# A change to a kernel

A Trainium2 kernel in Tile for eight cores. Each change is traced through the code before it is run; then its result is given, and at the end why.

## The inputs

From the reference program:

~~~python
D_MODEL = 1024
BATCH = 1
SEQ = 512
DEPTH = 1
HEAD_DIM = 64
A_HEADS = 8
A_WIDTH = A_HEADS * HEAD_DIM
DECAY_LORA = 64
ICLR_LORA = 64
GATE_LORA = 160
GN_EPS = 64e-5
B_HEADS = 8
B_WIDTH = B_HEADS * HEAD_DIM
MOBA_BLOCK = 256
MOBA_TOP_K = 3
MOBA_Q_CHUNK = 16
FFN_HIDDEN = ((8 * D_MODEL // 3 + 255) // 256) * 256
RMS_EPS = 1e-6
SHIFT_WIDTH = 3 * A_WIDTH + DECAY_LORA + ICLR_LORA + GATE_LORA
PROJ_WIDTH = SHIFT_WIDTH + 3 * B_WIDTH + 2 * D_MODEL
kernel_name = "hybrid_rwkv7_moba_gated_block"
_drawn_inputs = setup_float32
def setup_float32(seed: int = 0) -> dict:
    key = jax.random.key(0)
    ks = jax.random.split(key, 22)
    L = DEPTH
    f32 = jnp.float32
    def nrm(k, shape, scale):
        return jax.random.normal(k, shape, f32) * scale
    return {
        "x": nrm(ks[0], (BATCH, SEQ, D_MODEL), 1.0),
        "norm_mix_g": 1.0 + nrm(ks[1], (L, D_MODEL), 0.02),
        "w_in": nrm(ks[2], (L, D_MODEL, PROJ_WIDTH), D_MODEL ** -0.5),
        "mu_shift": jax.random.uniform(ks[3], (L, SHIFT_WIDTH), f32),
        "w0": jax.random.uniform(ks[4], (L, A_WIDTH), f32, -6.0, 0.0),
        "w_decay_up": nrm(ks[5], (L, DECAY_LORA, A_WIDTH), 0.5 * DECAY_LORA ** -0.5),
        "a0": nrm(ks[6], (L, A_WIDTH), 0.5),
        "w_iclr_up": nrm(ks[7], (L, ICLR_LORA, A_WIDTH), ICLR_LORA ** -0.5),
        "w_gate_up": nrm(ks[8], (L, GATE_LORA, A_WIDTH), GATE_LORA ** -0.5),
        "k_k": 0.85 + nrm(ks[9], (L, A_WIDTH), 0.05),
        "k_a": 1.0 + nrm(ks[10], (L, A_WIDTH), 0.05),
        "r_k": nrm(ks[11], (L, A_HEADS, HEAD_DIM), 0.1),
        "ln_x_w": 1.0 + nrm(ks[12], (L, A_WIDTH), 0.02),
        "ln_x_b": nrm(ks[13], (L, A_WIDTH), 0.02),
        "w_up_a": nrm(ks[14], (L, A_WIDTH, D_MODEL), A_WIDTH ** -0.5),
        "w_up_b": nrm(ks[15], (L, B_WIDTH, D_MODEL), B_WIDTH ** -0.5),
        "w_o": nrm(ks[16], (L, D_MODEL, D_MODEL), D_MODEL ** -0.5),
        "norm_ffn_g": 1.0 + nrm(ks[17], (L, D_MODEL), 0.02),
        "w_ffn_in": nrm(ks[18], (L, D_MODEL, 2 * FFN_HIDDEN), D_MODEL ** -0.5),
        "w_ffn_out": nrm(ks[19], (L, FFN_HIDDEN, D_MODEL), FFN_HIDDEN ** -0.5),
        "norm_final_g": 1.0 + nrm(ks[20], (D_MODEL,), 0.02),
    }
def setup_float32(seed=0):
    import zlib
    import numpy as np
    out = dict(_drawn_inputs(seed))
    spreads = {}
    factors = {'norm_mix_g': 3.801,
     'w_decay_up': 7.212,
     'k_k': 27.079,
     'k_a': 3.041,
     'ln_x_w': 61.998,
     'ln_x_b': 59.278,
     'norm_ffn_g': 11.659,
     'norm_final_g': 8.763}
    for name, (base, spread) in spreads.items():
        noise = np.random.default_rng([zlib.crc32(name.encode()), seed]).standard_normal(out[name].shape)
        drawn = base * np.exp(spread * noise) if base else spread * noise
        out[name] = __import__('jax').numpy.asarray(drawn.astype(out[name].dtype))
    for name, factor in factors.items():
        out[name] = (out[name] * factor).astype(out[name].dtype)
    return out
def setup_inputs():
    return {k: jnp.asarray(v).astype(jnp.bfloat16) for k, v in setup_float32(0).items()}
~~~

## The kernel

This version passes the check below. Parts that the changes do not touch are left out, as marked.

~~~python
import contextlib
import ml_dtypes
import numpy as np
import concourse.bass as bass
from concourse import mybir
BF = mybir.dt.bfloat16
F = mybir.dt.float32
ALU = mybir.AluOpType
ACT = mybir.ActivationFunctionType
KAPPA = 0.5 * float(np.exp(-0.5))
GROUPS = [list(range(8))]
def input_shard_spec():
    eight = ("core_a", "core_b", "hbm")
    spec = {"x": (None, eight, None), "w_ffn_out": (None, eight, None), "r_k": (None, eight, None)}
    for n in ("w0", "a0", "k_k", "k_a", "ln_x_w", "ln_x_b"):
        spec[n] = (None, eight)
    for n in ("w_decay_up", "w_iclr_up"):
        spec[n] = (None, None, eight)
    return spec
def _consts():
    p = np.arange(128)
    c = {}
    c["ident"] = np.eye(128)
    same = (p[:, None] // 64) == (p[None, :] // 64)
    s, t = p[:, None], p[None, :]
    sc, t6 = p[:, None] % 64, np.arange(64)[None, :]
    tt, ss = p[:, None] % 32, np.arange(32)[None, :]
    lv = []
    for b in (1, 2, 4, 8, 16):
        lv.append((tt // (2 * b) == ss // (2 * b)) & (tt % (2 * b) >= b) & (ss % (2 * b) < b))
    lev1T = (tt // 2 == ss // 2) & (ss % 2 >= 1) & (tt % 2 < 1)
    c["lev01"] = np.concatenate([lv[0], lev1T], 1)
    c["lev"] = np.concatenate(lv[1:], 1)
    c["i32"] = tt == ss
    c["mMD"] = np.concatenate([sc < t6, sc <= t6], 1)
    c["mLE"] = np.concatenate([(sc < 32) & (t6 >= 32), sc <= t6], 1)
    c["neg_qk"] = np.where(p[None, :] > p[:, None], -1e20, 0.0)
    c["neg_kq"] = np.where(p[:, None] > p[None, :], -1e20, 0.0)
    sm = np.zeros((128, 2, 32))
    for k in range(2):
        for q in range(128):
            sm[q, k, k * 16 + q % 16] = 1.0
    c["sumM"] = sm.reshape(128, 64)
    cols, off = {}, 0
    for k, v in c.items():
        cols[k] = (off, v.shape[1])
        off += v.shape[1]
    arr = np.concatenate([np.asarray(v, np.float32) for v in c.values()], 1).astype(ml_dtypes.bfloat16)
    return arr, cols
def kernel(tc, ins, outs):
    nc = tc.nc
    out = outs[0]
    pid = nc.sync.partition_id()
    with contextlib.ExitStack() as st:
# ... lines 55 to 57 left out
        def S(shape, dt=BF, name=None, tag=None, bufs=1):
            cnt[0] += 1
            nm = f"{name or 's'}_{cnt[0]}"
            return sb.tile(shape, dt, name=nm, tag=tag or nm, bufs=bufs)
        BUFS = {"pj": 3, "ch": 4, "tp": 1}
        def PM(tag, shape=(128, 512), dt=F):
            cnt[0] += 1
            return pp.tile(list(shape), dt, name=f"{tag}_{cnt[0]}", tag=tag, bufs=BUFS[tag])
        sync, act, dve, pe, pool = nc.sync, nc.scalar, nc.vector, nc.tensor, nc.gpsimd
        mm = pe.matmul
        def load(dst, src, **kw):
            sync.dma_start(out=dst, in_=src, **kw)
        def colv(ap):
            return ap.rearrange("(p o) -> p o", o=1)
# ... lines 72 to 77 left out
        def C(k):
            o, n = ccol[k]
            return cst[:, o : o + n]
        ident = C("ident")
# ... lines 82 to 84 left out
        w_in = ins["w_in"][0].rearrange("(k p) c -> p k c", p=128)
        def cols(base, n=64):
            return w_in[:, :, bass.ds(pid * n + base, n)]
        wl = S([128, 8, 128], name="wl")
# ... lines 89 to 93 left out
        prf = S([128, 12], F, name="prf")
        pool.memset(prm[:], 0.0)
        mu = ins["mu_shift"][0]
        load(prm[0:64, 0:3], mu[0:1536].rearrange("(a h c) -> h c a", a=3, h=8)[bass.ds(pid, 1)].rearrange("h c a -> (h c) a"), allow_slow_non_contiguous=True)
        load(prm[:, 8:9], colv(mu[1536:1664]))
        for j, n in enumerate(("w0", "a0", "k_k", "k_a")):
            pool.dma_start(out=prm[0:64, 3 + j : 4 + j], in_=colv(ins[n][0]))
        wda = S([128, 64], name="wda")
        load(wda[0:64], ins["w_decay_up"][0])
# ... lines 103 to 106 left out
        dve.memset(dz[:, 0:256], 0.0)
        pool.memset(dz[:, 256:512], 0.0)
        wm = PM("pj")
        def warm(n, cols_=512):
            for _ in range(n):
                mm(wm[:, 0:cols_], dz[:, 0:128], dz[:, 0:cols_], start=True, stop=True)
        warm(7)
        halfneg = S([128, 4], F, name="halfneg")
        pool.memset(halfneg[:], -0.5)
        KA = S([128, 512], name="KA")
        QA = S([128, 512], name="QA")
        mugd = S([128, 2], name="mugd")
        c21 = S([128, 2], F, name="c21")
        rmask = S([128, 256], BF, name="rmask")
        dve.memset(rmask[:], 1.0)
        dve.memset(rmask[:].rearrange("p (c t) -> p c t", t=64)[:, :, 0:1], 0.0)
        dve.memset(KA[64:128, :], 0.0)
        dve.memset(KA[64:65, :], 1.0)
        dve.memset(QA[64:128, :], 0.0)
        dve.memset(QA[96:98, :], 1.0)
        pool.memset(mugd[:], 0.0)
        pool.memset(c21[64:128, :], -0.5)
        Pt = [S([128, 4, 65], BF, name="Pt") for _ in range(2)]
        VB = [S([128, 2, 65], BF, name="VB") for _ in range(2)]
# ... lines 131 to 133 left out
        hT = S([128, 9, 512], name="hT", tag="hT")
# ... lines 135 to 159 left out
        def exchange(dst, src, **pat):
            with tc.collective(replica_groups=GROUPS, shared_outs=[dst], sems=1) as cc:
                (recv,) = cc.sems
                inc = cc.remote_dma_broadcast_einops(dst, src, remote_sem=recv, **pat)
                cc.wait_inc(recv, inc, acquire=[dst])
        exchange(hT[:, 1:9], hTo[:].rearrange("p k t -> p (k t)"), repeat="R p f -> S p R f")
        hTv = hT[:, 1:9].rearrange("p r (k t) -> p k r t", t=64)
        scr = S([1, 8], name="scr")
        pairf = S([128, 128], F, name="pairf")
        pa_ = np.arange(128)
        pairnp = ((pa_[:, None] % 32 == pa_[None, :] % 32) & (pa_[:, None] // 64 == pa_[None, :] // 64)).astype(np.float32)
        pdram = nc.inline_tensor(pairnp, name="pairs")
        load(scr[:], hTo[0:1, 0, 0:8])
        wvv = S([128, 8, 128], name="wvv")
        wqk = S([128, 8, 128], name="wqk")
        load(wvv[:, :, 0:64], cols(1024))
        load(wvv[:, :, 64:128], cols(2848))
        lo = ccol["neg_qk"][0]
        load(cst[:, 128:lo], cdram[:, 128:lo])
        load(wqk[:, :, 0:64], cols(1824))
        load(wqk[:, :, 64:128], cols(2336))
        load(cst[:, lo:], cdram[:, lo:])
        hpv = S([128, 8], name="hpv")
        load(hpv[:], hT[:, bass.ds(pid, 1), :].rearrange("p o (k t) -> p (o k) t", t=64)[:, :, 63], allow_slow_non_contiguous=True)
        pos = np.arange(512)
        al = np.zeros((8, 2, 512), np.float32)
# ... lines 186 to 193 left out
        lnb = S([128, 64], name="lnb")
# ... lines 195 to 225 left out
        for p_ in range(2):
            for h in range(2):
                o = 64 * p_ + 32 * h
                load(gf[o : o + 32, :], ins["norm_final_g"][512 * h : 512 * h + 512].partition_broadcast(32))
        dve.tensor_copy(prf[:], prm[:])
        dve.tensor_copy(prf[64:128, 3:6], prf[0:64, 3:6])
        dve.tensor_copy(prf[64:128, 1:2], prf[0:64, 0:1])
        om = S([128, 12], F, name="om")
        dve.tensor_scalar(om[:], prf[:], -1.0, 1.0, ALU.mult, ALU.add)
        hb = S([128, 2], F, name="hb")
        dve.tensor_scalar(hb[:], prf[:, 3:5], 0.5, None, ALU.mult)
        dve.tensor_scalar(c21[0:64, 0:1], prf[0:64, 6:7], 0.5, None, ALU.mult)
        dve.tensor_scalar(c21[0:64, 1:2], prf[0:64, 6:7], -0.5, 1.0, ALU.mult, ALU.add)
        def proj(ps, w, lohi=(0, 512)):
            r0, r1 = lohi[0] // 64, lohi[1] // 64
            for k in range(8):
                mm(ps[:].rearrange("p (r t) -> p r t", t=64), w[:, k, :], hTv[:, k, r0:r1], start=k == 0, stop=k == 7)
        HS = [(0, 0, 256), (1, 256, 512)]
        H_ = lambda shape, dt, nm: [S(shape, dt, name=nm) for _ in range(2)]
        wa, kr, vv = H_([128, 256], BF, "wa"), H_([128, 256], BF, "kr"), H_([128, 256], BF, "vv")
        twd, thw, tha = H_([64, 256], BF, "twd"), H_([128, 256], F, "thw"), H_([128, 256], BF, "tha")
        cs, kkf, sq = H_([128, 256], F, "cs"), H_([128, 256], BF, "kkf"), H_([64, 256], BF, "sq")
        fac, kb, IP = H_([128, 256], BF, "fac"), H_([128, 256], BF, "kb"), H_([128, 256], BF, "IP")
        kn, KB, KBh = H_([128, 256], BF, "kn"), H_([128, 256], BF, "KB"), H_([128, 256], BF, "KBh")
        ssb, inv = H_([128, 2], F, "ssb"), H_([128, 2], F, "inv")
        AR = H_([128, 2, 2, 128], BF, "AR")
        DG = H_([64, 4, 64], BF, "DG")
        tsw, tsk, tsv = H_([128, 256], F, "tsw"), H_([128, 256], F, "tsk"), H_([128, 256], F, "tsv")
        psw, psk, psv, pwa, pss, pbk = ([None] * 2 for _ in range(6))
        c4 = lambda ap: ap.rearrange("p (c t) -> p c t", t=64)
        i4v = lambda ap: ap.rearrange("p (i c t) -> p i c t", i=2, c=2)
        P4 = lambda n: Pt[n][:].rearrange("p (i c) t -> p i c t", c=2)
        AR5 = lambda n: AR[n][:].rearrange("p i a (c t) -> p i a c t", c=2)
        def half(n):
            return (256 * n, 256 * n + 256)
        def projw(n):
            psw[n] = PM("pj", (128, 256))
            proj(psw[n], wl, half(n))
        def projk(n):
            psk[n] = PM("pj", (128, 256))
            proj(psk[n], wkr, half(n))
        def t_(dst, ps, j, n):
            act.activation(dst[n][:], ps[n][:], ACT.Copy, scale=om[:, j : j + 1])
        def sh_(o, t, ps, j, n):
            dve.scalar_tensor_tensor(o[n][:, 1:256], ps[n][:, 0:255], prf[:, j : j + 1], t[n][:, 1:256], ALU.mult, ALU.add)
            if n == 0:
                dve.tensor_copy(o[0][:, 0:1], t[0][:, 0:1])
            else:
                dve.scalar_tensor_tensor(o[1][:, 0:1], ps[0][:, 255:256], prf[:, j : j + 1], t[1][:, 0:1], ALU.mult, ALU.add)
        def twd_(n):
            act.activation(twd[n][:], wa[n][0:64, :], ACT.Tanh)
        def pwa_(n):
            pwa[n] = [PM("ch", (128, 256)) for _ in range(2)]
            for j, (lw, rh) in enumerate(((wda[0:64], twd[n][:]), (wda[64:128], wa[n][64:128, :]))):
                for o in (0, 64):
                    mm(pwa[n][j][o : o + 64, :], lw, rh, start=True, stop=True, skip_group_check=True)
        def th_(dst, n, j):
            act.activation(dst[n][:], pwa[n][j][:], ACT.Tanh, scale=0.5, bias=hb[:, j : j + 1])
        def kkl(n):
            dve.tensor_scalar(kkf[n][0:64], kr[n][0:64], prf[0:64, 5:6], None, ALU.mult)
            dve.tensor_tensor(sq[n][:], kkf[n][0:64], kkf[n][0:64], ALU.mult)
        def kku(n):
            act.activation(kkf[n][64:128], kr[n][0:64], ACT.Copy, scale=prf[0:64, 5:6])
        def ssq_(n):
            pss[n] = PM("ch", (128, 2))
            for i in range(2):
                mm(pss[n][:, i : i + 1], sq[n][:, 128 * i : 128 * i + 128], onec[0:64, :], start=i == 0, stop=True, skip_group_check=True)
        def ssb_(n):
            dve.tensor_scalar(ssb[n][:], pss[n][:], 1e-24, None, ALU.max)
            pool.tensor_tensor(inv[n][:], ssb[n][:], halfneg[:, 0:2], ALU.pow)
        def plus1(n):
            dve.tensor_scalar(thw[n][:], thw[n][:], 1.0, None, ALU.add)
        def scan_(n):
            dve.tensor_tensor_scan(cs[n][:], rmask[:], thw[n][:], 0.0, ALU.mult, ALU.add)
        def fac_(n):
            pool.tensor_scalar(fac[n][:], tha[n][:], c21[:, 0:1], c21[:, 1:2], ALU.mult, ALU.add)
        def exps(n):
            act.activation(Pt[n][:, :, 1:65], c4(cs[n][:]), ACT.Exp, scale=-KAPPA)
            act.activation(IP[n][:], cs[n][:], ACT.Exp, scale=KAPPA)
        def bc_(n):
            pbk[n] = PM("ch", (128, 256))
            for i in range(2):
                mm(pbk[n][:, 128 * i : 128 * i + 128], inv[n][:, i : i + 1].to_broadcast([128, 128]), identf[:], start=i == 0, stop=True, skip_group_check=True)
        def knAB(n):
            dve.tensor_tensor(kn[n][:], pbk[n][:], kkf[n][:], ALU.mult)
            dve.tensor_tensor(kb[n][0:64], kr[n][0:64], fac[n][0:64], ALU.mult)
            dve.tensor_tensor(AR5(n)[:, :, 0], i4v(kn[n][:]), P4(n)[:, :, :, 0:64], ALU.mult)
            dve.tensor_tensor(kb[n][64:128], kn[n][64:128], fac[n][64:128], ALU.mult)
            dve.tensor_tensor(KB[n][0:64], kb[n][0:64], IP[n][0:64], ALU.mult)
            dve.tensor_tensor(KB[n][64:128], kb[n][64:128], IP[n][64:128], ALU.mult)
        def projv(n, ks):
            if ks[0] == 0:
                psv[n] = PM("pj", (128, 256))
            for k in ks:
                mm(psv[n][:].rearrange("p (r t) -> p r t", t=64), wvv[:, k, :], hTv[:, k, 4 * n : 4 * n + 4], start=k == 0, stop=k == 7)
        psq = []
        def projq(ks):
            if ks[0] == 0:
                psq.append(PM("pj"))
            for k in ks:
                mm(psq[0][:].rearrange("p (r t) -> p r t", t=64), wqk[:, k, :], hTv[:, k], start=k == 0, stop=k == 7)
        R = lambda a_, b_: list(range(a_, b_))
        projw(0)
        t_(tsw, psw, 8, 0)
        sh_(wa, tsw, psw, 8, 0)
        projw(1)
        t_(tsw, psw, 8, 1)
        twd_(0)
        sh_(wa, tsw, psw, 8, 1)
        projk(0)
        pwa_(0)
        t_(tsk, psk, 1, 0)
        sh_(kr, tsk, psk, 1, 0)
        th_(thw, 0, 0)
        projk(1)
        twd_(1)
        pwa_(1)
        th_(tha, 0, 1)
        kkl(0)
        plus1(0)
        t_(tsk, psk, 1, 1)
        th_(thw, 1, 0)
        projv(0, R(0, 3))
        ssq_(0)
        scan_(0)
        ssb_(0)
        fac_(0)
        kku(0)
        sh_(kr, tsk, psk, 1, 1)
        projv(0, R(3, 8))
        projv(1, R(0, 4))
        plus1(1)
        kkl(1)
        exps(0)
        ssq_(1)
        projv(1, R(4, 8))
        bc_(0)
        scan_(1)
        ssb_(1)
        th_(tha, 1, 1)
        fac_(1)
        kku(1)
        t_(tsv, psv, 2, 0)
        exps(1)
        t_(tsv, psv, 2, 1)
        sh_(vv, tsv, psv, 2, 0)
        projq(R(0, 4))
        knAB(0)
        bc_(1)
        knAB(1)
        L01, Lb, XX = [None] * 2, [None] * 2, [None] * 2
        MD, LE = H_([128, 2, 2, 64], BF, "MD"), H_([128, 2, 2, 64], BF, "LE")
        G, KBt, Vt = H_([128, 2, 128], BF, "G"), H_([128, 2, 128], BF, "KBt"), H_([128, 2, 64], BF, "Vt")
        lev = C("lev").rearrange("p (b s) -> p b s", b=4)
        mk = lambda k: C(k).unsqueeze(1).to_broadcast([128, 2, 128])
        def lmat(n):
            pL = PM("ch", (128, 2, 2, 32))
            for a in range(2):
                for i in range(2):
                    for q in range(4):
                        ts = slice(32 * q, 32 * q + 32)
                        tok = slice(128 * i + 32 * q, 128 * i + 32 * q + 32)
                        x_, y_ = AR[n][64:128, i, 0, ts], KB[n][64:128, tok]
                        mm(pL[ts, a, i, :], x_ if a == 0 else y_, y_ if a == 0 else x_, start=(i == 0 and a == 0), stop=True, skip_group_check=True)
            L01[n] = S([128, 2, 2, 32], name="L01")
            dve.tensor_tensor(L01[n][:], pL[:], C("lev01").rearrange("p (a s) -> p a s", a=2).unsqueeze(2).to_broadcast([128, 2, 2, 32]), ALU.mult)
            XX[n] = S([128, 2, 2, 32], name="XX")
            dve.tensor_tensor(XX[n][:].rearrange("p a i s -> p (a i) s"), L01[n][:].rearrange("p a i s -> p (a i) s"), C("i32").unsqueeze(1).to_broadcast([128, 4, 32]), ALU.add)
            Lb[n] = S([128, 4, 2, 32], name="Lb")
            dve.tensor_tensor(Lb[n][:], pL[:, 0].unsqueeze(1).to_broadcast([128, 4, 2, 32]), lev.unsqueeze(2).to_broadcast([128, 4, 2, 32]), ALU.mult)
        WTs = [None] * 2
        def lw(n, b):
            pW = PM("ch", (128, 2, 32))
            for i in range(2):
                for q in range(4):
                    ts = slice(32 * q, 32 * q + 32)
                    mm(pW[ts, i, :], Lb[n][ts, b, i, :], XX[n][ts, 1, i, :], start=i == 0, stop=True, tile_position=(32 * q, 32 * q), skip_group_check=True)
            WTs[n] = S([128, 2, 32], name="WT")
            act.copy(WTs[n][:], pW[:])
        def lx(n, b):
            WT = WTs[n]
            pX = PM("ch", (128, 2, 2, 32))
            for i in range(2):
                for q in range(4):
                    ts = slice(32 * q, 32 * q + 32)
                    mm(pX[ts, 0, i, :], WT[ts, i, :], XX[n][ts, 0, i, :], start=i == 0, stop=True, tile_position=(32 * q, 32 * q), skip_group_check=True)
                    mm(pX[ts, 1, i, :], XX[n][ts, 0, i, :], WT[ts, i, :], start=False, stop=True, tile_position=(32 * q, 32 * q), skip_group_check=True)
            XN = S([128, 2, 2, 32], name="XN")
            dve.tensor_tensor(XN[:], pX[:], XX[n][:], ALU.add)
            XX[n] = XN
        CK = [(slice(0, 64), 0), (slice(64, 128), 1)]
        def mats(n, hp):
            p_ = PM("ch", (128, 2, 2, 64))
            first = True
            for i in range(2):
                for cs_, c in CK:
                    tok = slice(128 * i + 64 * c, 128 * i + 64 * c + 64)
                    mm(p_[cs_, i], KB[n][hp : hp + 64, tok], AR[n][hp : hp + 64, i, :, cs_], start=i == 0, stop=True, skip_group_check=True)
            dst, m = (MD, "mMD") if hp == 0 else (LE, "mLE")
            dve.tensor_tensor(dst[n][:].rearrange("p i a t -> p i (a t)"), p_[:].rearrange("p i a t -> p i (a t)"), mk(m), ALU.mult)
        def aT_(n):
            p_ = PM("tp", (128, 2, 64), BF)
            for i in range(2):
                pe.transpose(p_[:, i, :], AR[n][0:64, i, 0, :], ident[0:64, 0:64])
            act.copy(G[n][:, :, 0:64], p_[:])
        def kbT_(n):
            p_ = PM("tp", (128, 2, 128), BF)
            for i in range(2):
                pe.transpose(p_[:, i, :], KBh[n][:, 128 * i : 128 * i + 128], ident)
            act.copy(KBt[n][:], p_[:])
        def vT_(n):
            p_ = PM("tp", (128, 2, 128), BF)
            for i in range(2):
                pe.transpose(p_[:, i, :], vv[n][:, 128 * i : 128 * i + 128], ident)
            act.copy(Vt[n][:], p_[:, :, 0:64])
            act.copy(VB[n][:, :, 0:64], p_[:, :, 64:128])
        def mv_(n):
            p_ = PM("ch", (128, 2, 64))
            for i in range(2):
                for cs_, c in CK:
                    mm(p_[cs_, i, :], MD[n][cs_, i, 0, :], Vt[n][cs_, i, :], start=i == 0, stop=True, skip_group_check=True)
            act.copy(G[n][:, :, 64:128], p_[:])
        def scaleR(n):
            for hp in (0, 64):
                dve.tensor_tensor(AR5(n)[hp : hp + 64, :, 1], i4v(kr[n][64:128, :]), P4(n)[64:128, :, :, 1:65], ALU.mult)
        def scaleP(n):
            pool.tensor_tensor(c4(KBh[n][:]), c4(KB[n][:]), Pt[n][:, :, 64:65].to_broadcast([128, 4, 64]), ALU.mult)
            pool.tensor_tensor(DG[n][:], ident[0:64, 0:64].unsqueeze(1).to_broadcast([64, 4, 64]), Pt[n][0:64, :, 64:65].to_broadcast([64, 4, 64]), ALU.mult)
        def applyX(n, rhs):
            pz = PM("ch", (128, 2, 128))
            for i in range(2):
                for q in range(4):
                    ts = slice(32 * q, 32 * q + 32)
                    mm(pz[ts, i, :], XX[n][ts, 1, i, :], rhs[ts, i, :], start=i == 0, stop=True, tile_position=(32 * q, 32 * q), skip_group_check=True)
            return pz
        Z0, G2, Z = H_([128, 2, 128], BF, "Z0"), H_([128, 2, 128], BF, "G2"), H_([128, 2, 128], BF, "Z")
        FT, H, GT = H_([64, 2, 2, 64], BF, "FT"), H_([64, 2, 2, 64], F, "H"), H_([64, 2, 128], BF, "GT")
        pY = [None] * 2
        def z0(n):
            pz = applyX(n, G[n])
            act.copy(Z0[n][:], pz[:])
        def g2_(n):
            pg = PM("ch", (128, 2, 128))
            for i in range(2):
                for cs_, c in CK:
                    mm(pg[cs_, i, :], LE[n][cs_, i, 0, :], Z0[n][cs_, i, :], start=i == 0, stop=True, skip_group_check=True)
            dve.tensor_tensor(G2[n][:], pg[:], G[n][:], ALU.add)
        def z1(n):
            pz = applyX(n, G2[n])
            act.copy(Z[n][:], pz[:])
        def trans(n):
            p2 = [PM("ch", (64, 2, 2, 64)) for _ in range(2)]
            for h in range(2):
                p_ = p2[h]
                rs = slice(64 * h, 64 * h + 64)
                for i in range(2):
                    mm(p_[:, 0, i, :], Z[n][rs, i, 0:64], KBt[n][rs, i, 64:128], start=i == 0, stop=True, skip_group_check=True)
                for i in range(2):
                    mm(p_[:, 1, i, :], KBt[n][rs, i, 64:128], Z[n][rs, i, 64:128], start=False, stop=False, skip_group_check=True)
                    mm(p_[:, 1, i, :], KBt[n][rs, i, 0:64], Vt[n][rs, i, :], start=False, stop=True, skip_group_check=True)
            for h in range(2):
                dve.tensor_tensor(FT[n][:, :, h, :], p2[h][:, 0], DG[n][:].rearrange("p (i h) t -> p i h t", h=2)[:, :, h, :], ALU.add)
                act.copy(H[n][:, :, h, :], p2[h][:, 1])
# ... lines 489 to 496 left out
        add = S([128, 4, 64], name="add")
        def step(c):
            n, i, h = c // 4, (c // 2) % 2, c % 2
            pS = PM("ch", (64, 64))
            mm(pS[:], FT[n][:, i, h, :], Sb[:, c, :])
            dve.tensor_tensor(Sb[:, c + 1, :], pS[:], H[n][:, i, h, :], ALU.add)
        def ybase(n):
            pY[n] = PM("ch", (128, 2, 64))
            for i in range(2):
                for cs_, c in CK:
                    mm(pY[n][cs_, i, :], LE[n][cs_, i, 1, :], Z[n][cs_, i, 64:128], start=i == 0, stop=False, skip_group_check=True)
                    mm(pY[n][cs_, i, :], MD[n][cs_, i, 1, :], Vt[n][cs_, i, :], start=False, stop=False, skip_group_check=True)
            pGT = [PM("ch", (64, 2, 64)) for _ in range(2)]
            for i in range(2):
                for cs_, c in CK:
                    mm(pGT[c][:, i, :], Z[n][cs_, i, 0:64], LE[n][cs_, i, 1, :], start=i == 0, stop=True, skip_group_check=True)
            for cs_, c in CK:
                dve.tensor_tensor(GT[n][:, :, cs_], pGT[c][:], AR[n][0:64, :, 1, cs_], ALU.add)
        def ychunk(c):
            n, i, h = c // 4, (c // 2) % 2, c % 2
            rs = slice(64 * h, 64 * h + 64)
            mm(pY[n][rs, i, :], GT[n][:, i, rs], Sb[:, c, :], start=False, stop=True, skip_group_check=True)
        def stats(i):
            py = pY[i // 2][:, i % 2, :]
            dve.bn_stats(st6[:, i, :], py)
            dve.bn_aggr(mv[:, i, :], st6[:, i, :])
            dve.tensor_scalar(ve[:, i : i + 1], mv[:, i, 1:2], 64e-5, None, ALU.add)
            pool.tensor_tensor(rsd[:, i : i + 1], ve[:, i : i + 1], halfneg[:, 0:1], ALU.pow)
            dve.scalar_tensor_tensor(yc[:, i, :], py, mv[:, i, 0:1], lnw[:], ALU.subtract, ALU.mult)
        def yout(i):
            dve.scalar_tensor_tensor(yab[:, i, 0:64], yc[:, i, :], rsd[:, i : i + 1], add[:, i, :], ALU.mult, ALU.add)
        def ytr(i):
            pty = PM("tp", (128, 128), BF)
            pe.transpose(pty[:], yab[:, i, :], ident)
            act.copy(yT[:, 128 * i : 128 * i + 128], pty[:])
        rk = H_([64, 256], BF, "rk")
        bon = S([128, 4], F, name="bon")
        def bonus(n):
            act.copy(rk[n][:], kr[n][64:128, :])
            dve.tensor_tensor(rk[n][:], rk[n][:], kb[n][0:64], ALU.mult)
            pbn = PM("pj", (128, 2))
            for i in range(2):
                mm(pbn[:, i : i + 1], rk[n][:, 128 * i : 128 * i + 128], rkc[:], start=i == 0, stop=True, skip_group_check=True)
            act.copy(bon[:, 2 * n : 2 * n + 2], pbn[:])
            for i in range(2):
                ii = 2 * n + i
                dve.scalar_tensor_tensor(add[:, ii, :], Vt[n][:, i, :], bon[:, ii : ii + 1], lnb[:], ALU.mult, ALU.add)
        mx = S([128, 4], F, name="mx")
        mxb = S([128, 4], name="mxb")
        QB = S([128, 512], name="QB")
        pex, av = [None] * 4, {}
        def qk_():
            act.activation(QA[0:64, :], psq[0][0:64, :], ACT.Copy, scale=0.125)
            act.copy(KA[0:64, :], psq[0][64:128, :])
        def score(i):
            n = 128 * (i + 1)
            pq = PM("pj", (128, n))
            mm(pq[:], QA[0:98, 128 * i : n], KA[0:98, 0:n], start=True, stop=False)
            mm(pq[:, 128 * i : n], ident, C("neg_qk"), start=False, stop=True)
            dve.tensor_reduce(mx[:, i : i + 1], pq[:], mybir.AxisListType.X, ALU.max)
            dve.tensor_scalar(mxb[:, i : i + 1], mx[:, i : i + 1], -1.0, None, ALU.mult)
        def maxrow():
            pmr = PM("pj")
            for i in range(4):
                mm(pmr[64:65, 128 * i : 128 * i + 128], mxb[:, i : i + 1], ident, start=i == 0, stop=True, skip_group_check=True)
            act.copy(QB[64:65, :], pmr[64:65, :])
        def att(j):
            n = 512 - 128 * j
            pk = PM("pj", (128, n))
            mm(pk[:], KA[0:98, 128 * j : 128 * j + 128], QB[0:98, 128 * j : 512], start=True, stop=False)
            mm(pk[:, 0:128], ident, C("neg_kq"), start=False, stop=True)
            pex[j] = S([128, n], name="pexp")
            act.activation(pex[j][:], pk[:], ACT.Exp)
        def pv(j):
            if j == 0:
                av["o"] = PM("pj", (128, 4, 65))
            for i in range(j, 4):
                mm(av["o"][:, i, :], pex[j][:, 128 * (i - j) : 128 * (i - j) + 128], VB[j // 2][:, j % 2, :], start=(i == 0 and j == 0), stop=i == j, skip_group_check=True)
            if j == 3:
                rec = S([128, 4], F, name="rec")
                dve.reciprocal(rec[:], av["o"][:, :, 64])
                dve.tensor_tensor(yab[:, :, 64:128], av["o"][:, :, 0:64], rec[:].unsqueeze(2).to_broadcast([128, 4, 64]), ALU.mult)
        sgT = S([128, 8, 2, 64], name="sgT")
        sgR = S([128, 8, 2, 64], name="sgR")
        pgt = {}
        def gate(j, ks):
            if ks[0] == 0:
                pgt[j] = PM("pj")
            for k in ks:
                mm(pgt[j][:].rearrange("p (r t) -> p r t", t=64), wgt[:, k, j, :], hTv[:, k], start=k == 0, stop=k == 7)
            if ks[-1] == 7:
                th = S([128, 512], name="gth", tag="gth", bufs=2)
                act.activation(th[:], pgt[j][:], ACT.Tanh, scale=0.5)
                pool.tensor_scalar(sgT[:, :, j, :], th[:].rearrange("p (s t) -> p s t", t=64), 0.5, 0.5, ALU.mult, ALU.add)
        def gate_x():
            exchange(sgR[:].rearrange("p r j t -> p r (j t)"), sgT[:].rearrange("p s j t -> p (s j t)"), rearrange="R p (S f) -> S p R f")
        gTo = S([64, 8, 64], name="gTo")
        sgd = S([128, 2, 64], name="sgd")
        def lora():
            pgd = PM("pj", (128, 2, 65))
            first = True
            for m, n in ((0, 128), (1, 32)):
                for k in range(8):
                    lw_ = wgd[:, k, 128 * m : 128 * m + n]
                    mm(pgd[0:n, m, 1:65], lw_, hTo[:, k, :], start=first, stop=k == 7, skip_group_check=True)
                    first = False
                    mm(pgd[0:n, m, 0:1], lw_, hpv[:, k : k + 1], start=False, stop=k == 7, skip_group_check=True)
            mgf = S([128, 2], F, name="mgf")
            omg = S([128, 2], F, name="omg")
            dve.tensor_copy(mgf[:], mugd[:])
            dve.tensor_scalar(omg[:], mugd[:], -1.0, 1.0, ALU.mult, ALU.add)
            for m, n in ((0, 128), (1, 32)):
                tg = S([128, 64], F, name="tg")
                sg_ = S([128, 64], F, name="sg_")
                th = S([128, 64], F, name="thg")
                act.activation(tg[0:n], pgd[0:n, m, 1:65], ACT.Copy, scale=omg[0:n, m : m + 1])
                dve.scalar_tensor_tensor(sg_[0:n], pgd[0:n, m, 0:64], mgf[0:n, m : m + 1], tg[0:n], ALU.mult, ALU.add)
                act.activation(th[0:n], sg_[0:n], ACT.Tanh, scale=0.5)
                dve.tensor_scalar(sgd[0:n, m, :], th[0:n], 0.5, 0.5, ALU.mult, ALU.add)
        def lora2():
            pg_ = PM("pj", (64, 8, 64))
            for r in range(8):
                mm(pg_[:, r, :], wgu[:, 64 * r : 64 * r + 64], sgd[:, 0, :], start=r == 0, stop=False, skip_group_check=True)
                mm(pg_[:, r, :], wgu2[:, 64 * r : 64 * r + 64], sgd[0:32, 1, :], start=False, stop=True, skip_group_check=True)
            act.copy(gTo[:], pg_[:])
        def hi(f, *a):
            with tc.high_priority():
                f(*a)
        def both(f, *a):
            for n in range(2):
                hi(f, n, *a)
        gl = [(j, k) for j in range(2) for k in range(8)]
        def G_(n):
            for _ in range(n):
                j, k = gl.pop(0)
                gate(j, R(k, k + 1))
        lmat(0)
        projq(R(4, 8))
        lmat(1)
        both(lw, 0)
        G_(1)
        qk_()
        both(lx, 0)
        both(scaleP)
        scaleR(0)
        vT_(0)
        G_(2)
        both(lw, 1)
        G_(1)
        both(lx, 1)
        scaleR(1)
        sh_(vv, tsv, psv, 2, 1)
        G_(2)
        both(lw, 2)
        mats(0, 0)
        mats(1, 0)
        pool.tensor_copy(QB[:], QA[:])
        G_(1)
        both(lx, 2)
        vT_(1)
        G_(1)
        both(lw, 3)
        aT_(0)
        aT_(1)
        G_(1)
        mv_(0)
        mv_(1)
        both(lx, 3)
        mats(0, 64)
        mats(1, 64)
        G_(2)
        both(z0)
        kbT_(0)
        G_(2)
        both(g2_)
        kbT_(1)
        score(0)
        G_(1)
        both(z1)
        score(1)
        G_(2)
        gate_x()
        both(trans)
        dve.tensor_copy(Sb[:, 1, :], H[0][:, 0, 0, :])
        step(1)
        score(2)
        ybase(0)
        step(2)
        score(3)
        ybase(1)
        step(3)
        ychunk(1)
        maxrow()
        step(4)
        stats(0)
        ychunk(2)
        ychunk(3)
        att(0)
        step(5)
        stats(1)
        bonus(0)
        att(1)
        step(6)
        ychunk(4)
        ychunk(5)
        stats(2)
        bonus(1)
        ychunk(6)
        ychunk(7)
        stats(3)
        att(2)
        att(3)
        pv(0)
        pv(1)
        pv(2)
        lora()
        pv(3)
        for i in range(4):
            yout(i)
        for i in range(4):
            ytr(i)
        lora2()
        man2.__exit__(None, None, None)
        warm2 = dz
        yR = S([128, 8, 64], name="yR")
        exchange(yR[:], yT[:], rearrange="R p (S f) -> S p R f")
        dve.tensor_tensor(yR[0:64], yR[0:64], gTo[:], ALU.mult)
        pu = [PM("pj", (128, 8, 64)) for _ in range(2)]
        mixT = S([128, 8, 64], name="mixT")
        for q in range(2):
# ... lines 727 to 764 left out
        TG = ("pj", "ch", "pj", "ch", "pj", "ch")
# ... lines 766 to 839 left out
~~~

## The check

Each version is built for the chip and then run in the instruction-level simulator with its race detector on. The run must end, and the outputs must be finite and agree with the reference within bounds. A version can fail by a data race, a semaphore race, a deadlock, NaN or inf, wrong values, a read of memory that it has not written, or a refusal by the build. The simulator fills memory that was never written with NaN and refuses most reads of bytes that still belong to an earlier tile. Tile gives a tile its slot at its first write; tiles of one tag take their slots in the order in which the code first writes them, while other ready work may be reordered; a deadlock over slots is found when the kernel is built.

## Change 1, to the kernel above

~~~diff
--- before.py
+++ after.py
@@ -32,6 +32,8 @@
     c["lev01"] = np.concatenate([lv[0], lev1T], 1)
     c["lev"] = np.concatenate(lv[1:], 1)
     c["i32"] = tt == ss
+    c["shift"] = p[None, :] == p[:, None] + 1
+    c["carry"] = (p[:, None] == 127) & (p[None, :] == 0)
     c["mMD"] = np.concatenate([sc < t6, sc <= t6], 1)
     c["mLE"] = np.concatenate([(sc < 32) & (t6 >= 32), sc <= t6], 1)
     c["neg_qk"] = np.where(p[None, :] > p[:, None], -1e20, 0.0)
@@ -110,7 +112,7 @@
         def warm(n, cols_=512):
             for _ in range(n):
                 mm(wm[:, 0:cols_], dz[:, 0:128], dz[:, 0:cols_], start=True, stop=True)
-        warm(7)
+        warm(6)
         halfneg = S([128, 4], F, name="halfneg")
         pool.memset(halfneg[:], -0.5)
         KA = S([128, 512], name="KA")
@@ -170,9 +172,12 @@
         pairnp = ((pa_[:, None] % 32 == pa_[None, :] % 32) & (pa_[:, None] // 64 == pa_[None, :] // 64)).astype(np.float32)
         pdram = nc.inline_tensor(pairnp, name="pairs")
         load(scr[:], hTo[0:1, 0, 0:8])
-        wvv = S([128, 8, 128], name="wvv")
+        wvv = S([128, 8, 192], name="wvv")
+        wvr = S([128, 8, 64], name="wvr")
+        muv = S([128, 64], name="muv")
         wqk = S([128, 8, 128], name="wqk")
-        load(wvv[:, :, 0:64], cols(1024))
+        load(wvr[:], cols(1024))
+        load(muv[:], mu[bass.ds(pid * 64 + 1024, 64)].partition_broadcast(128))
         load(wvv[:, :, 64:128], cols(2848))
         lo = ccol["neg_qk"][0]
         load(cst[:, 128:lo], cdram[:, 128:lo])
@@ -236,13 +241,15 @@
         dve.tensor_scalar(hb[:], prf[:, 3:5], 0.5, None, ALU.mult)
         dve.tensor_scalar(c21[0:64, 0:1], prf[0:64, 6:7], 0.5, None, ALU.mult)
         dve.tensor_scalar(c21[0:64, 1:2], prf[0:64, 6:7], -0.5, 1.0, ALU.mult, ALU.add)
+        pool.tensor_tensor(wvv[:, :, 128:192], wvr[:], muv[:].unsqueeze(1).to_broadcast([128, 8, 64]), ALU.mult)
+        pool.tensor_tensor(wvv[:, :, 0:64], wvr[:], wvv[:, :, 128:192], ALU.subtract)
         def proj(ps, w, lohi=(0, 512)):
             r0, r1 = lohi[0] // 64, lohi[1] // 64
             for k in range(8):
                 mm(ps[:].rearrange("p (r t) -> p r t", t=64), w[:, k, :], hTv[:, k, r0:r1], start=k == 0, stop=k == 7)
         HS = [(0, 0, 256), (1, 256, 512)]
         H_ = lambda shape, dt, nm: [S(shape, dt, name=nm) for _ in range(2)]
-        wa, kr, vv = H_([128, 256], BF, "wa"), H_([128, 256], BF, "kr"), H_([128, 256], BF, "vv")
+        wa, kr = H_([128, 256], BF, "wa"), H_([128, 256], BF, "kr")
         twd, thw, tha = H_([64, 256], BF, "twd"), H_([128, 256], F, "thw"), H_([128, 256], BF, "tha")
         cs, kkf, sq = H_([128, 256], F, "cs"), H_([128, 256], BF, "kkf"), H_([64, 256], BF, "sq")
         fac, kb, IP = H_([128, 256], BF, "fac"), H_([128, 256], BF, "kb"), H_([128, 256], BF, "IP")
@@ -250,7 +257,7 @@
         ssb, inv = H_([128, 2], F, "ssb"), H_([128, 2], F, "inv")
         AR = H_([128, 2, 2, 128], BF, "AR")
         DG = H_([64, 4, 64], BF, "DG")
-        tsw, tsk, tsv = H_([128, 256], F, "tsw"), H_([128, 256], F, "tsk"), H_([128, 256], F, "tsv")
+        tsw, tsk = H_([128, 256], F, "tsw"), H_([128, 256], F, "tsk")
         psw, psk, psv, pwa, pss, pbk = ([None] * 2 for _ in range(6))
         c4 = lambda ap: ap.rearrange("p (c t) -> p c t", t=64)
         i4v = lambda ap: ap.rearrange("p (i c t) -> p i c t", i=2, c=2)
@@ -281,9 +288,10 @@
                     mm(pwa[n][j][o : o + 64, :], lw, rh, start=True, stop=True, skip_group_check=True)
         def th_(dst, n, j):
             act.activation(dst[n][:], pwa[n][j][:], ACT.Tanh, scale=0.5, bias=hb[:, j : j + 1])
+        def sqa(n):
+            act.activation(sq[n][:], kr[n][0:64], ACT.Square, scale=prf[0:64, 5:6])
         def kkl(n):
             dve.tensor_scalar(kkf[n][0:64], kr[n][0:64], prf[0:64, 5:6], None, ALU.mult)
-            dve.tensor_tensor(sq[n][:], kkf[n][0:64], kkf[n][0:64], ALU.mult)
         def kku(n):
             act.activation(kkf[n][64:128], kr[n][0:64], ACT.Copy, scale=prf[0:64, 5:6])
         def ssq_(n):
@@ -306,18 +314,33 @@
             pbk[n] = PM("ch", (128, 256))
             for i in range(2):
                 mm(pbk[n][:, 128 * i : 128 * i + 128], inv[n][:, i : i + 1].to_broadcast([128, 128]), identf[:], start=i == 0, stop=True, skip_group_check=True)
-        def knAB(n):
+        def knA(n):
             dve.tensor_tensor(kn[n][:], pbk[n][:], kkf[n][:], ALU.mult)
             dve.tensor_tensor(kb[n][0:64], kr[n][0:64], fac[n][0:64], ALU.mult)
+        def knB(n):
+            dve.tensor_tensor(kb[n][64:128], kn[n][64:128], fac[n][64:128], ALU.mult)
             dve.tensor_tensor(AR5(n)[:, :, 0], i4v(kn[n][:]), P4(n)[:, :, :, 0:64], ALU.mult)
-            dve.tensor_tensor(kb[n][64:128], kn[n][64:128], fac[n][64:128], ALU.mult)
-            dve.tensor_tensor(KB[n][0:64], kb[n][0:64], IP[n][0:64], ALU.mult)
-            dve.tensor_tensor(KB[n][64:128], kb[n][64:128], IP[n][64:128], ALU.mult)
-        def projv(n, ks):
-            if ks[0] == 0:
-                psv[n] = PM("pj", (128, 256))
+            dve.tensor_tensor(KB[n][:], kb[n][:], IP[n][:], ALU.mult)
+        Vp = H_([128, 2, 64], BF, "Vp")
+        Vt = H_([128, 2, 64], BF, "Vt")
+        hq = hT[:, 1:9].rearrange("p r (k t) -> p k r t", t=64)
+        def projv(n, i, ks):
+            if i == 0 and ks[0] == 0:
+                psv[n] = PM("pj", (128, 2, 192))
             for k in ks:
-                mm(psv[n][:].rearrange("p (r t) -> p r t", t=64), wvv[:, k, :], hTv[:, k, 4 * n : 4 * n + 4], start=k == 0, stop=k == 7)
+                for h in range(2):
+                    mm(psv[n][64 * h : 64 * h + 64, i, :], hq[:, k, 4 * n + 2 * i + h, :], wvv[:, k, :], start=(i == 0 and k == 0), stop=k == 7, skip_group_check=True)
+        def vp_(n):
+            act.copy(Vp[n][:], psv[n][:, :, 128:192])
+        def vs_(n):
+            for i in range(2):
+                mm(psv[n][:, i, 0:64], C("shift"), Vp[n][:, i, :], start=False, stop=True, skip_group_check=True)
+                if n or i:
+                    prev = Vp[0][:, 1, :] if i == 0 else Vp[n][:, 0, :]
+                    mm(psv[n][:, i, 0:64], C("carry"), prev, start=False, stop=True, skip_group_check=True)
+        def vc_(n):
+            act.copy(Vt[n][:], psv[n][:, :, 0:64])
+            act.copy(VB[n][:, :, 0:64], psv[n][:, :, 64:128])
         psq = []
         def projq(ks):
             if ks[0] == 0:
@@ -340,46 +363,52 @@
         projk(1)
         twd_(1)
         pwa_(1)
+        sqa(0)
+        plus1(0)
+        kkl(0)
+        t_(tsk, psk, 1, 1)
+        projv(0, 0, R(0, 4))
+        ssq_(0)
+        projv(0, 0, R(4, 8))
+        sh_(kr, tsk, psk, 1, 1)
         th_(tha, 0, 1)
-        kkl(0)
-        plus1(0)
-        t_(tsk, psk, 1, 1)
+        ssb_(0)
         th_(thw, 1, 0)
-        projv(0, R(0, 3))
-        ssq_(0)
         scan_(0)
-        ssb_(0)
         fac_(0)
         kku(0)
-        sh_(kr, tsk, psk, 1, 1)
-        projv(0, R(3, 8))
-        projv(1, R(0, 4))
+        sqa(1)
+        projv(0, 1, R(0, 6))
+        bc_(0)
+        projv(0, 1, R(6, 8))
+        kkl(1)
         plus1(1)
-        kkl(1)
         exps(0)
+        th_(tha, 1, 1)
         ssq_(1)
-        projv(1, R(4, 8))
-        bc_(0)
+        projv(1, 0, R(0, 8))
+        ssb_(1)
         scan_(1)
-        ssb_(1)
-        th_(tha, 1, 1)
         fac_(1)
         kku(1)
-        t_(tsv, psv, 2, 0)
+        knA(0)
+        vp_(0)
+        projv(1, 1, R(0, 4))
+        bc_(1)
+        projv(1, 1, R(4, 8))
         exps(1)
-        t_(tsv, psv, 2, 1)
-        sh_(vv, tsv, psv, 2, 0)
-        projq(R(0, 4))
-        knAB(0)
-        bc_(1)
-        knAB(1)
+        knB(0)
+        vs_(0)
+        vp_(1)
+        knA(1)
         L01, Lb, XX = [None] * 2, [None] * 2, [None] * 2
         MD, LE = H_([128, 2, 2, 64], BF, "MD"), H_([128, 2, 2, 64], BF, "LE")
-        G, KBt, Vt = H_([128, 2, 128], BF, "G"), H_([128, 2, 128], BF, "KBt"), H_([128, 2, 64], BF, "Vt")
+        G, KBt = H_([128, 2, 128], BF, "G"), H_([128, 2, 128], BF, "KBt")
         lev = C("lev").rearrange("p (b s) -> p b s", b=4)
         mk = lambda k: C(k).unsqueeze(1).to_broadcast([128, 2, 128])
+        pLs = [None] * 2
         def lmat(n):
-            pL = PM("ch", (128, 2, 2, 32))
+            pL = pLs[n] = PM("ch", (128, 2, 2, 32))
             for a in range(2):
                 for i in range(2):
                     for q in range(4):
@@ -387,6 +416,8 @@
                         tok = slice(128 * i + 32 * q, 128 * i + 32 * q + 32)
                         x_, y_ = AR[n][64:128, i, 0, ts], KB[n][64:128, tok]
                         mm(pL[ts, a, i, :], x_ if a == 0 else y_, y_ if a == 0 else x_, start=(i == 0 and a == 0), stop=True, skip_group_check=True)
+        def lmatv(n):
+            pL = pLs[n]
             L01[n] = S([128, 2, 2, 32], name="L01")
             dve.tensor_tensor(L01[n][:], pL[:], C("lev01").rearrange("p (a s) -> p a s", a=2).unsqueeze(2).to_broadcast([128, 2, 2, 32]), ALU.mult)
             XX[n] = S([128, 2, 2, 32], name="XX")
@@ -433,21 +464,15 @@
             for i in range(2):
                 pe.transpose(p_[:, i, :], KBh[n][:, 128 * i : 128 * i + 128], ident)
             act.copy(KBt[n][:], p_[:])
-        def vT_(n):
-            p_ = PM("tp", (128, 2, 128), BF)
-            for i in range(2):
-                pe.transpose(p_[:, i, :], vv[n][:, 128 * i : 128 * i + 128], ident)
-            act.copy(Vt[n][:], p_[:, :, 0:64])
-            act.copy(VB[n][:, :, 0:64], p_[:, :, 64:128])
         def mv_(n):
             p_ = PM("ch", (128, 2, 64))
             for i in range(2):
                 for cs_, c in CK:
                     mm(p_[cs_, i, :], MD[n][cs_, i, 0, :], Vt[n][cs_, i, :], start=i == 0, stop=True, skip_group_check=True)
             act.copy(G[n][:, :, 64:128], p_[:])
-        def scaleR(n):
-            for hp in (0, 64):
-                dve.tensor_tensor(AR5(n)[hp : hp + 64, :, 1], i4v(kr[n][64:128, :]), P4(n)[64:128, :, :, 1:65], ALU.mult)
+        def scaleR(n, *hps):
+            for hp in hps:
+                pool.tensor_tensor(AR5(n)[hp : hp + 64, :, 1], i4v(kr[n][64:128, :]), P4(n)[64:128, :, :, 1:65], ALU.mult)
         def scaleP(n):
             pool.tensor_tensor(c4(KBh[n][:]), c4(KB[n][:]), Pt[n][:, :, 64:65].to_broadcast([128, 4, 64]), ALU.mult)
             pool.tensor_tensor(DG[n][:], ident[0:64, 0:64].unsqueeze(1).to_broadcast([64, 4, 64]), Pt[n][0:64, :, 64:65].to_broadcast([64, 4, 64]), ALU.mult)
@@ -531,19 +556,20 @@
             act.copy(yT[:, 128 * i : 128 * i + 128], pty[:])
         rk = H_([64, 256], BF, "rk")
         bon = S([128, 4], F, name="bon")
+        bv = S([128, 4, 64], F, name="bv")
         def bonus(n):
-            act.copy(rk[n][:], kr[n][64:128, :])
-            dve.tensor_tensor(rk[n][:], rk[n][:], kb[n][0:64], ALU.mult)
+            pool.tensor_tensor(rk[n][:].rearrange("p (i t) -> p i t", i=2), AR[n][0:64, :, 1, :], KB[n][0:64].rearrange("p (i t) -> p i t", i=2), ALU.mult)
+        def bonus2(n):
             pbn = PM("pj", (128, 2))
             for i in range(2):
                 mm(pbn[:, i : i + 1], rk[n][:, 128 * i : 128 * i + 128], rkc[:], start=i == 0, stop=True, skip_group_check=True)
             act.copy(bon[:, 2 * n : 2 * n + 2], pbn[:])
             for i in range(2):
                 ii = 2 * n + i
-                dve.scalar_tensor_tensor(add[:, ii, :], Vt[n][:, i, :], bon[:, ii : ii + 1], lnb[:], ALU.mult, ALU.add)
+                act.activation(bv[:, ii, :], Vt[n][:, i, :], ACT.Copy, scale=bon[:, ii : ii + 1])
+            pool.tensor_tensor(add[:, 2 * n : 2 * n + 2, :], bv[:, 2 * n : 2 * n + 2, :], lnb[:].unsqueeze(1).to_broadcast([128, 2, 64]), ALU.add)
         mx = S([128, 4], F, name="mx")
         mxb = S([128, 4], name="mxb")
-        QB = S([128, 512], name="QB")
         pex, av = [None] * 4, {}
         def qk_():
             act.activation(QA[0:64, :], psq[0][0:64, :], ACT.Copy, scale=0.125)
@@ -559,11 +585,11 @@
             pmr = PM("pj")
             for i in range(4):
                 mm(pmr[64:65, 128 * i : 128 * i + 128], mxb[:, i : i + 1], ident, start=i == 0, stop=True, skip_group_check=True)
-            act.copy(QB[64:65, :], pmr[64:65, :])
+            act.copy(QA[64:65, :], pmr[64:65, :])
         def att(j):
             n = 512 - 128 * j
             pk = PM("pj", (128, n))
-            mm(pk[:], KA[0:98, 128 * j : 128 * j + 128], QB[0:98, 128 * j : 512], start=True, stop=False)
+            mm(pk[:], KA[0:98, 128 * j : 128 * j + 128], QA[0:98, 128 * j : 512], start=True, stop=False)
             mm(pk[:, 0:128], ident, C("neg_kq"), start=False, stop=True)
             pex[j] = S([128, n], name="pexp")
             act.activation(pex[j][:], pk[:], ACT.Exp)
@@ -631,90 +657,106 @@
                 j, k = gl.pop(0)
                 gate(j, R(k, k + 1))
         lmat(0)
+        vc_(0)
+        vs_(1)
+        lmatv(0)
+        projq(R(0, 4))
+        knB(1)
+        scaleR(0, 0)
+        lw(0, 0)
         projq(R(4, 8))
         lmat(1)
-        both(lw, 0)
-        G_(1)
+        lx(0, 0)
         qk_()
-        both(lx, 0)
-        both(scaleP)
-        scaleR(0)
-        vT_(0)
+        lmatv(1)
+        vc_(1)
+        scaleR(1, 0)
+        score(0)
+        lw(0, 1)
+        lw(1, 0)
+        scaleR(0, 64)
+        scaleR(1, 64)
+        score(1)
+        lx(0, 1)
+        lx(1, 0)
+        score(2)
+        mats(0, 0)
+        aT_(0)
+        lw(0, 2)
+        lw(1, 1)
         G_(2)
-        both(lw, 1)
-        G_(1)
-        both(lx, 1)
-        scaleR(1)
-        sh_(vv, tsv, psv, 2, 1)
+        scaleP(0)
+        lx(0, 2)
+        lx(1, 1)
+        score(3)
+        mats(1, 0)
+        aT_(1)
+        mv_(0)
+        lw(0, 3)
+        lw(1, 2)
         G_(2)
-        both(lw, 2)
-        mats(0, 0)
-        mats(1, 0)
-        pool.tensor_copy(QB[:], QA[:])
-        G_(1)
-        both(lx, 2)
-        vT_(1)
-        G_(1)
-        both(lw, 3)
-        aT_(0)
-        aT_(1)
-        G_(1)
-        mv_(0)
+        mats(0, 64)
+        scaleP(1)
+        lx(0, 3)
+        lx(1, 2)
         mv_(1)
-        both(lx, 3)
-        mats(0, 64)
-        mats(1, 64)
-        G_(2)
-        both(z0)
         kbT_(0)
         G_(2)
-        both(g2_)
+        bonus(0)
+        maxrow()
+        mats(1, 64)
+        z0(0)
+        lw(1, 3)
+        G_(2)
+        bonus(1)
+        g2_(0)
+        lx(1, 3)
         kbT_(1)
-        score(0)
-        G_(1)
-        both(z1)
-        score(1)
         G_(2)
-        gate_x()
-        both(trans)
+        z1(0)
+        z0(1)
+        att(0)
+        trans(0)
+        g2_(1)
         dve.tensor_copy(Sb[:, 1, :], H[0][:, 0, 0, :])
         step(1)
-        score(2)
+        G_(1)
+        z1(1)
         ybase(0)
         step(2)
-        score(3)
-        ybase(1)
+        att(1)
+        trans(1)
         step(3)
         ychunk(1)
-        maxrow()
+        ybase(1)
         step(4)
-        stats(0)
         ychunk(2)
         ychunk(3)
-        att(0)
+        stats(0)
+        att(2)
+        bonus2(0)
         step(5)
         stats(1)
-        bonus(0)
-        att(1)
+        att(3)
         step(6)
         ychunk(4)
         ychunk(5)
         stats(2)
-        bonus(1)
+        pv(0)
+        bonus2(1)
         ychunk(6)
         ychunk(7)
         stats(3)
-        att(2)
-        att(3)
-        pv(0)
         pv(1)
         pv(2)
-        lora()
         pv(3)
         for i in range(4):
             yout(i)
         for i in range(4):
             ytr(i)
+        G_(5)
+        gate_x()
+        lora()
         lora2()
         man2.__exit__(None, None, None)
         warm2 = dz
~~~

### Trace

1. Hunks in order:
- `_consts` gains `shift` and `carry`, 256 more columns in `cst`, ahead of `neg_qk`.
- `warm(7)` becomes `warm(6)`.
- `wvv` grows to 192 columns. `wvr` and `muv` are new, with DMA loads, and two pool ops fill `wvv`.
- `vv` and `tsv` go.
- `sqa` (ACT Square) replaces the DVE square.
- `knAB` splits into `knA`/`knB`.
- `projv` writes `psv` as [128, 2, 192] with tokens on partitions. `vp_`, `vs_`, `vc_` replace `sh_` and `vT_`.
- `lmat` splits off `lmatv`.
- `scaleR` moves to pool. `bonus` splits, with new `bv`.
- `QB` goes, and `maxrow` writes `QA[64:65]`.
- The main order is rewritten. `gate_x` moves after the last `G_`.

2. Constants. Is `cst` filled where `C("shift")` reads? `lo = ccol["neg_qk"][0]` is computed from the dictionary, and `load(cst[:, 128:lo], cdram[:, 128:lo])` covers the two new blocks. The declaration of `cst` is left out, so its width cannot be seen. The 0/1 values are exact in bf16.

3. Weights. `muv` takes `mu[pid*64+1024 : +64]`, the same region as plane a=2 of `mu[0:1536]`, and `wvr` takes `cols(1024)`. Pool writes `wvv[128:192] = w*mu`, then `wvv[0:64] = w - w*mu`; columns 64:128 come from `cols(2848)`. All 192 columns are written before `projv`. Operands are in SBUF, which GpSimd may use.

4. `projv`. `hq[:, k, 4n+2i+h, :]` is a [128, 64] stationary operand; the output is `psv[n][64h:64h+64, i, :]`, 192 columns. The tile is 384 fp32, 1536 bytes, so one bank. Does the start flag clear too much? It is set for i=0, k=0 at h=0 and h=1. On the Trainium skill's PSUM page a first matmul clears bits over the bank times the quadrants written, so h=0 clears quadrants 0-1 and h=1 clears 2-3. The next, i=0, k=1, adds. At i=1, k=0 the columns 192:384 still have clear bits, so it overwrites. Last, i=1, k=7, adds. Token 256n+128i+64h+t falls on partition 64h+t, as `Vt` needs.

5. `vs_`. `vp_` copies columns 128:192 after all of `projv(n, 1, ...)`. `shift` has a one at (p, p+1), so output m gains `Vp[m-1]`. `carry` puts row 127 of the previous block on row 0: for n=0, i=1 from `Vp[0][:, 0]`; for n=1, i=0 from `Vp[0][:, 1]`. Token 0 gains nothing, as `tensor_copy(o[0][:, 0:1], ...)` had it. Bits on columns 0:64 are set by `projv`, so `start=False` adds, a `stop` in between having no effect on the bits. ACT's read and PE's write of this bank are dependences on one tile, which Tile orders. `vc_(0)` follows `vs_(0)`, and `vc_(1)` follows `vs_(1)`.

6. Tag `pj`, three slots. `wm`, `psw0`, `psw1` fill them. `psk0` takes that of `wm`; `psk1` and `psv0` take those of `psw0` and `psw1`, whose readers precede. `psv1` needs a psk slot: the last reader, `sh_(kr, tsk, psk, 1, 1)`, which also reads `ps[0][:, 255:256]`, stands before `projv(1, 0, ...)`. `psq` takes the other. `score(0)` comes after `vc_(0)`, so a slot is free; `score(1)` after `vc_(1)` and `qk_`.

7. Could `pgt[1]` block? Calls of `G_` add up to 2+2+2+2 for j=0, then 2+1+5 for j=1: 16, the length of `gl`. While `pgt[1]` is open, `att` tiles, `pbn` and `av["o"]` pass. At most `pgt[1]` and `av["o"]` stay, leaving one slot turning over. A strict rotation would jam at `pgt[1]`, but slots come from a free pool, and `pY[0]` already outlives more than three later `ch` tiles in the passing version. No cycle.

8. Tag `ch`, four slots. `pwa` takes four; `pss0` takes that of `pwa[0][0]`, whose reader `th_(thw, 0, 0)` stands earlier. `pbk0` follows `th_(tha, 0, 1)`, and `pss1` follows both reads of `pwa[1]`. `pL0` is released by `lmatv(0)` before `lw(0, 0)`. At the widest, `ybase(1)` holds `pY0`, `pY1` and two `pGT`: four, with the `trans(1)` tiles already read. It fits.

9. Inverse order. For n=0: lw/lx 0, 1, 2, 3; for n=1 likewise, one stage behind, with `WTs[n]` per half. `z0(0)` follows `lx(0, 3)` and `z0(1)` follows `lx(1, 3)`. `lmat(1)` follows `knB(1)`, which has `exps(1)` ahead.

10. Other reads. `mats(0, 0)` follows `scaleR(0, 0)`; `mats(0, 64)` follows `scaleR(0, 64)`. `mv_(0)` follows `vc_(0)` and `mats(0, 0)`. `kbT_(n)` follows `scaleP(n)`. `g2_(1)` has `mats(1, 64)` ahead. `trans(1)` follows `z1(1)` and precedes `step(4)`, the first n=1 step; `step(6)` is last. `ychunk(4)` has `ybase(1)`. All names are written first.

11. `scaleR` on pool. For hp=0 the inputs start at partition 64 and the output at 0. Is that legal? The operands are SBUF, three free dims, two inputs on the same start. The skill's GPSIMD page says core k owns its 16 partitions but states no ban on a different output start; this stays a residual risk. The page warns that successive Pool instructions do not order the cores: `bonus` on pool reads the `AR[0:64, :, 1]` that `scaleR` wrote. That is a tracked dependence for which Tile emits the needed wait.

12. `bonus`. The product is r·P times kb·IP, with P = exp(-KAPPA·cs) and IP its inverse. `pwa_` writes both partition halves alike, so P from 64:128 matches IP from 0:64. cs is at most 128, exponent 38.8, within bf16 range. Only rounding changes. `add` is complete before `yout`.

13. `QA` without `QB`. Scores read row 64, memset to 0, against the `KA` row of ones. All four `score` calls stand before `maxrow()`, and `att(0)` after it, so the write-after-read on `QA[64:65]` is tracked. `mxb` has all four columns.

14. `sqa` squares kr·k_k in fp32 with a [64, 1] scale, and `ssq_` follows. `gate_x` needs both gates; `G_(5)` finishes j=1 first. The lines of `man2` are left out.

15. Weighing: no fault follows from the printed lines. The riskiest new access is the `vs_` accumulation into the open `psv` bank, closed by the bits `projv` set and by `vp_` preceding `vs_` on the same tile. Next is the partition-shifting pool `scaleR`. The forecast is a pass.

Verdict before the run: it passes the check (chance of passing: 73 in 100).

### Result

The version passed the check.

## Why change 1 passed

A near version read memory that it had not written, or went out of bounds:

~~~text
concourse.bass_interp.WorkerFailure: Worker process crashed during simulation: 1 (exit code 1), 2 (exit code 1), 3 (exit code 1), 4 (exit code 1), 5 (exit code 1), 6 (exit code 1), 7 (exit code 1), 8 (exit code 1)
Worker 1 raised RuntimeError: Attempt to read data for sbuf tensor QB_148_537 (id: 136) accessed memory that's partially uninitialized
(The other workers' errors are in this exception's `raised`, and on stderr.)
~~~

From that version to this one:

~~~diff
--- before.py
+++ after.py
@@ -571,5 +571,4 @@
         mx = S([128, 4], F, name="mx")
         mxb = S([128, 4], name="mxb")
-        QB = S([128, 512], name="QB")
         pex, av = [None] * 4, {}
         def qk_():
@@ -587,9 +586,9 @@
             for i in range(4):
                 mm(pmr[64:65, 128 * i : 128 * i + 128], mxb[:, i : i + 1], ident, start=i == 0, stop=True, skip_group_check=True)
-            act.copy(QB[64:65, :], pmr[64:65, :])
+            act.copy(QA[64:65, :], pmr[64:65, :])
         def att(j):
             n = 512 - 128 * j
             pk = PM("pj", (128, n))
-            mm(pk[:], KA[0:98, 128 * j : 128 * j + 128], QB[0:98, 128 * j : 512], start=True, stop=False)
+            mm(pk[:], KA[0:98, 128 * j : 128 * j + 128], QA[0:98, 128 * j : 512], start=True, stop=False)
             mm(pk[:, 0:128], ident, C("neg_kq"), start=False, stop=True)
             pex[j] = S([128, n], name="pexp")
~~~

The tightest place is the merge of `QB` into `QA`. `att` reads `QA[0:98, 128 * j : 512]`, so rows 0 to 97 must all be written.

They are. `dve.memset(QA[64:128, :], 0.0)` and `dve.memset(QA[96:98, :], 1.0)` cover rows 64 up, `qk_` writes `QA[0:64, :]`, and `maxrow` puts the negated row maxima in with `act.copy(QA[64:65, :], pmr[64:65, :])`. Row 64 must be 0 for the scores, because `KA[64:65, :]` is 1. All four `score` calls precede `maxrow()`, and that overwrite of `QA` is a tracked dependence.

The near version differs only in these lines: it declared `QB`, wrote just `QB[64:65, :]`, and read `QB[0:98, ...]`. Neither hunk removes any other copy into `QB`, so rows 0 to 63 and 65 to 97 had no writer. The message names `QB_148_537` as "partially uninitialized", which fits one row written of 98 read; the only line that reads `QB` is the `att` matmul. The deciding rule comes from the message and the check: for most reads, memory must be written under the name that is read.

On a chip. No chip run of this version is shown, and a pass in the simulator leaves that open.

The trace in hindsight. The forecast was right. Step 13 comes closest to the deciding place: it puts all four `score` calls before `maxrow()` and `att(0)` after it. It does not list who writes rows 0 to 97 of `QA`; step 10's "All names are written first" states the conclusion without that list. Step 15 ranks `vs_` first and leaves the `QA` merge out. The pass shows that the build accepts step 11's Pool operands, which start at 64 and write at 0, and that step 7's free-pool assumption causes no deadlock. Steps 2 and 14 note left-out lines, the width of `cst` and `man2`; the run raised no fault there.

To carry over. When a copied buffer is dropped and its copy goes too, list for the buffer now read which line writes each row range, and check that reads needing the old value of an overwritten row come first.
